# A change to a kernel

A Trainium2 kernel in raw Bass. Each change is traced through the code before it is run; then its result is given, and at the end why.

## The inputs

From the reference program:

~~~python
D_MODEL = 1024
BATCH = 1
SEQ = 256
DEPTH = 2
MEM_LEN = 256
EPS = 1e-6
Q_BLOCK = 128
A_HEADS = 8
A_QK_DIM = 64
A_V_DIM = 2 * A_QK_DIM
A_WIDTH = A_HEADS * A_V_DIM
B_WIDTH = D_MODEL // 2
CONV_W = 3
C_HEADS = 12
C_DIM = 128
C_WIDTH = C_HEADS * C_DIM
X_HEADS = 4
X_DIM = 128
X_WIDTH = X_HEADS * X_DIM
EVEN_MIX = A_WIDTH + B_WIDTH + X_WIDTH
ODD_MIX = C_WIDTH + X_WIDTH
EVEN_IN = 4 * A_WIDTH + 4 * B_WIDTH + 2 * X_WIDTH
ODD_IN = 4 * C_WIDTH + C_HEADS + 2 * X_WIDTH
N_EVEN = (DEPTH + 1) // 2
N_ODD = DEPTH // 2
HG_HEADS = 4
HG_DK = 128
HG_DV = 128
HG_WIDTH = HG_HEADS * HG_DK
HG_CHUNK = 32
CV_CH = D_MODEL - HG_HEADS * HG_DV
CV_K = 31
IN_COLS = 4 * HG_WIDTH + 2 * CV_CH
POOL_WINDOWS = (2, 4, 8, 16)
POOL_GROUPS = len(POOL_WINDOWS)
POOL_CH = D_MODEL // POOL_GROUPS
XA_HEADS = 4
XA_DH = D_MODEL // XA_HEADS
D_FF = -(-(8 * D_MODEL) // (3 * 256)) * 256
ALPHA = (2 * DEPTH) ** 0.25
BETA = (8 * DEPTH) ** -0.25
LN_EPS = 1e-5
RMS_EPS = 1e-6
def setup_inputs(seed=0):
    out = dict(first_inputs(seed))
    for name, value in second_inputs(seed + 1).items():
        if name != "x":
            out[name + "_2"] = value
    return out
def setup_inputs(seed=0):
    import zlib
    import numpy as np
    out = dict(_drawn_inputs(seed))
    spreads = {}
    factors = {'e_norm_g': 3.073,
     'e_a_q_norm_g': 8.0,
     'e_a_k_norm_g': 8.0,
     'e_a_out_norm_g': 7.713,
     'e_b_conv_b': 8.0,
     'e_x_q_norm_g': 8.0,
     'e_x_k_norm_g': 8.0,
     'e_mem_norm_g': 8.0,
     'o_norm_g': 8.0,
     'o_c_q_norm_g': 8.0,
     'o_c_k_norm_g': 8.0,
     'o_x_q_norm_g': 8.0,
     'o_x_k_norm_g': 8.0,
     'o_mem_norm_g': 8.0,
     'lb_param_2': 6.399,
     'mem_ln_g_2': 8.0,
     'mem_ln_b_2': 5.507,
     'hg_norm_g_2': 8.0,
     'cv_b_2': 64.0,
     'cv_ln_g_2': 200.0,
     'cv_ln_b_2': 200.0,
     'pool_scale_2': 8.0}
    for name, (base, spread) in spreads.items():
        noise = np.random.default_rng([zlib.crc32(name.encode()), seed]).standard_normal(out[name].shape)
        drawn = base * np.exp(spread * noise) if base else spread * noise
        out[name] = __import__('jax').numpy.asarray(drawn.astype(out[name].dtype))
    for name, factor in factors.items():
        out[name] = (out[name] * factor).astype(out[name].dtype)
    return out
~~~

## The kernel

This version passes the check below. Parts that the changes do not touch are left out, as marked.

~~~python
from contextlib import ExitStack
import numpy as np
import concourse.bass as bass
from concourse import mybir
F32 = mybir.dt.float32
F32R = mybir.dt.float32r
ALU = mybir.AluOpType
ACT = mybir.ActivationFunctionType
AX = mybir.AxisListType
P = 128
SEQ = 256
D = 1024
# ... lines 13 to 34 left out
UNIT0, BANK0 = {}, {}
_u = _k = 0
for _name, _kind, _n in PHASES:
    UNIT0[_name], BANK0[_name] = _u, _k
# ... lines 39 to 56 left out
HEADS = ([("A", h) for h in range(A_HEADS)] + [("X", h) for h in range(X_HEADS)]
# ... lines 58 to 69 left out
    phase, before, count, out_name = BESIDE[name]
# ... lines 71 to 81 left out
        return BANK0["e_beside"] + 2 * (hd // 4) + 2
    name, before, _, _ = BESIDE["o"]
    return BANK0[name] + before + 4 * (hd // 4) + 2
def z_unit(kind, hd):
    if kind in "AX":
        return BANK0["e_nat"] + 16
    name, before, _, _ = BESIDE["o"]
    z = hd // 2
    return BANK0[name] + before + (4 * (z // 2) + 2 + z % 2 if kind == "C" else C_HEADS + z) + 1
# ... lines 91 to 97 stand in the diff
    GCOL[_n] = _c
    _c += _r
for _n, _r in G2_ROWS:
    GCOL[_n] = _c
    _c += _r
G2_N = _c - 16
GCOL["cv_w"] = _c
G3_N = CV_K * 4
G_N = _c + G3_N
POWS = [("mem", 2), ("x", 2), ("mk_e", 8), ("aq", 32), ("ak", 32), ("xq_e", 8), ("h1", 2), ("mk_o", 8),
        ("cq", 24), ("ck_0", 16), ("ck_1", 8), ("xq_o", 8), ("mem2_0", 1), ("mem2_1", 1), ("hg", 8)]
# ... lines 109 to 111 left out
POW_AT, POW_N = {}, {}
_c = 0
for _i, (_n, _w) in enumerate(POWS):
    POW_AT[_n] = (_c, _w)
    POW_N[_n] = _i + 1
    _c += _w
POW_W = _c
TURNS = [("mem", 4), ("x", 4), ("h1", 4), ("h2", 4), ("mem2", 4), ("mix0", 4), ("xa0", 4), ("mix1", 4), ("xa1", 4)]
# ... lines 120 to 124 left out
def turned(name, groups=None):
    return TURN_AT[name] + (dict(TURNS)[name] if groups is None else groups)
# ... lines 127 to 145 left out
def build_program(nc, t, out):
    with ExitStack() as ctx:
        def sb(name, words, dt=F32):
            return ctx.enter_context(nc.sbuf_tensor(name, [P, words], dt))
        def sem(name):
            return ctx.enter_context(nc.semaphore(name))
# ... lines 152 to 158 left out
        nat = sb("nat", 14 * D)
        mkv = sb("mkv", 4 * D)
        att = sb("att", 4992)
        cst = sb("cst", C_N)
        gT = sb("gT", G_N)
        bc = sb("bc", 12)
        qs = sb("qs", 5)
        pow_in, pow_out = sb("pow_in", POW_W), sb("pow_out", POW_W)
# ... lines 167 to 171 left out
        bank = [ctx.enter_context(nc.psum_tensor(f"bank{i}", [P, 512], F32)) for i in range(8)]
# ... lines 173 to 187 left out
        def tv(ap):
            return ap.rearrange("p (k n) -> p k n", n=SEQ)
        hv = two(h[:, :], D)
        uh, ul, yh_, yl_ = tv(u_hi), tv(u_lo), tv(y_hi[:, :]), tv(y_lo[:, :])
        nrm = two(att[:, 0:2 * D], D)
        memA = tv(mkv[:, 2 * D:4 * D])
        MKT = tv(mkv[:, 0:D])
        MV = two(mkv[:, D:2 * D], 512)
        KT2 = tv(mkv[:, 0:2 * D])
        V2 = two(mkv[:, 2 * D:4 * D], D)
        def region(at, w):
            return two(nat[:, at:at + 2 * w], w)
        eQ, eK, eV, eZ = (region(2048 * i, D) for i in range(4))
        eXQ, eXZ = region(8192, 512), tv(nat[:, 9216:10240])
        eBH, eBC, eBB, eBZ = (tv(nat[:, 10240 + 1024 * i:11264 + 1024 * i]) for i in range(4))
        MKN = region(6144, 512)
        oQ, oK, oV = (region(3072 * i, 1536) for i in range(3))
        oZ = tv(nat[:, 9216:12288])
        oXQ, oXZ = region(12288, 512), tv(nat[:, 13312:14336])
        HA, HG, HQ, SF, SN = (tv(nat[:, 1024 * i:1024 * i + 1024]) for i in range(5))
        HV, GG = region(5120, 512), region(6144, 512)
        LF, HB, KT = (tv(nat[:, 7168 + 1024 * i:8192 + 1024 * i]) for i in range(3))
        KN, STM = region(0, 512), region(1024, 512)
        ON, SQ = region(3072, 512), region(4096, 512)
        STATE = nat[:, 10240:14336].rearrange("p (n w) -> p n w", w=512)
# ... lines 213 to 219 stand in the diff
        PSC = nat[:, 4096:5120]
        SG, HF = nat[:, 6144:7168], nat[:, 7168:8192]
        PM = nat[:, 8192:9728].rearrange("p (g n) -> p g n", n=384)
        PW = tv(nat[:, 9728:11776])
        PT_ = tv(att[:, 2 * D:4 * D])
        KT1 = tv(nat[:, 11776:13824])
        MLG, MLB = nat[:, 10240:11264], nat[:, 11264:12288]
        qk = [att[:, 512 * i:512 * i + 512] for i in range(2)]
        Sb = [att[:, 1024 + 768 * i:1792 + 768 * i] for i in range(2)]
        pT = [att[:, 2560 + 512 * i:3072 + 512 * i] for i in range(2)]
        ys = [att[:, 3584 + 512 * i:4096 + 512 * i] for i in range(2)]
        tp = att[:, 4608:4992]
        rows = nat[:, 13312:13696]
        msq = nat[:, 7168:8192]
# ... lines 234 to 250 left out
        lbs = small[:, 144:148]
        decay = small[:, 148:180]
        epsc = small[:, 180:181]
        w_landed = [sem("w_landed0"), sem("w_landed1")]
        hi_done, lo_done = sem("hi_done"), sem("lo_done")
        half_done, row0_done = sem("half_done"), sem("row0_done")
        bank_out = sem("bank_out")
        evacuated = sem("evacuated")
        x_in, cst_in, mem2_in = [sem("x_in0"), sem("x_in1")], sem("cst_in"), sem("mem2_in")
# ... lines 260 to 266 stand in the diff
        dve_step, act_step, pool_step = sem("dve_step"), sem("act_step"), sem("pool_step")
        gains_t, gains_ready = sem("gains_t"), sem("gains_ready")
        lam_sum, lam_exp = sem("lam_sum"), sem("lam_exp")
        nrm_ready = sem("nrm_ready")
        tT, tV, tL = sem("tT"), sem("tV"), sem("tL")
        memG_v, memG_ready = sem("memG_v"), sem("memG_ready")
        memA_in, ln_done, mem_ln_in = sem("memA_in"), sem("ln_done"), sem("mem_ln_in")
        mkn_ready, mk_t, mk_ready = sem("mkn_ready"), sem("mk_t"), sem("mk_ready")
        conv_ready, conv_hi, conv_lo = sem("conv_ready"), sem("conv_hi"), sem("conv_lo")
        qk_ready = sem("qk_ready")
        gate_ready = sem("gate_ready")
        h_ready = sem("h_ready")
        cf_split, cf_mm, cf_act, cf_dve, cum_mm, cum_ready = (
            sem(n) for n in ("cf_split", "cf_mm", "cf_act", "cf_dve", "cum_mm", "cum_ready"))
# ... lines 281 to 289 stand in the diff
        lb_exp, lb_sub = sem("lb_exp"), sem("lb_sub")
        h_split = sem("h_split")
        gate_part, gate_on, up_part, up_sum = (sem(n) for n in ("gate_part", "gate_on", "up_part", "up_sum"))
        pm_mm, pm_ev, pm_out, pw_scaled = sem("pm_mm"), sem("pm_ev"), sem("pm_out"), sem("pw_scaled")
        stored = sem("stored")
        block = ctx.enter_context(nc.Block())
        @block.sync
        def _(sp):
# ... lines 298 to 368 left out
            def row(r0, c, src, width=P):
                sp.dma_start(rows[r0:r0 + src.shape[0], c:c + width], src).then_inc(rows2_in, 16)
            row(0, P, t["e_b_conv_w"][0].rearrange("w (k p) -> (w k) p", p=P))
            row(12, P, t["e_b_conv_b"][0].rearrange("(k p) -> k p", p=P))
            for i, name in enumerate(("cv_b_2", "cv_ln_g_2", "cv_ln_b_2")):
                row(16 + 4 * i, P, t[name][0].rearrange("(k p) -> k p", p=P))
            row(28, P, t["lb_param_2"].rearrange("w (k p) -> (w k) p", p=P))
            for i, name in enumerate(("e_a_q_norm_g", "e_a_k_norm_g")):
                row(40 + i, P, t[name], 64)
                row(40 + i, P + 64, t[name], 64)
            for i, name in enumerate(("e_x_q_norm_g", "e_x_k_norm_g", "o_c_q_norm_g", "o_c_k_norm_g",
                                      "o_x_q_norm_g", "o_x_k_norm_g")):
                row(42 + i, P, t[name])
# ... lines 382 to 387 stand in the diff
            load(1, False, 4, t["e_w_mem_kv"][0][512:1024, 512:1024].rearrange("(k p) n -> p k n", p=P))
            w = t["e_w_in"][0]
            u = pairs(4, w, 0, 8)
            u = pairs(u, w, 6144, 2)
            u = pairs(u, w, 3072, 4)
            u = k8(u, w, 6656, 2)
            u = pairs(u, w, 2048, 4)
            u = k8(u, w, 4096, 8)
# ... lines 396 to 406 left out
            u = UNIT0["ab_t"]
# ... lines 408 to 432 left out
        def _(pe):
# ... lines 434 to 438 left out
            def k8_unit(slot, bk, xh, xl, wait_lo, wait_bank, fresh=None, between=None):
                for half in range(2):
                    if fresh is not None:
                        pe.wait_ge(tL, fresh[half])
# ... lines 443 to 445 left out
                    if half == 0 and wait_bank is not None:
                        pe.wait_ge(evacuated, wait_bank)
# ... lines 448 to 454 left out
            def row_unit(slot, part, banks, xh, xl, wait_lo, wait_bank, fresh=None, between=None):
                for half in range(2):
                    if fresh is not None:
                        pe.wait_ge(tL, fresh[half])
# ... lines 459 to 461 left out
                    for m in range(2):
                        if part == 0 and half == 0 and wait_bank is not None:
                            pe.wait_ge(evacuated, wait_bank + m)
# ... lines 465 to 500 left out
            def down_unit(slot, kt, wait_lo, first, last, banks=DOWN, wait_bank=None, between=None):
# ... lines 502 to 515 left out
                for half in range(2):
# ... lines 517 to 519 left out
                    for m in range(2):
                        xs = slice(P * m, P * m + P)
                        for n in range(2):
                            at = 2048 * slot + 1024 * half + 512 * n
                            if wait_bank is not None and half == 0 and m == 1 and n == 1:
                                pe.wait_ge(evacuated, wait_bank)
# ... lines 526 to 535 left out
            def turn_pairs(src, count, banks=(6, 7)):
                for _ in range(count):
                    n = turn_n[0]
                    turn_n[0] += 1
                    if n >= 4:
                        pe.wait_ge(tL, n - 1)
# ... lines 542 to 547 left out
            def turn_tile(src, m):
                for kh in range(2):
                    n = turn_n[0]
                    turn_n[0] += 1
                    pe.wait_ge(tL, n - 3)
# ... lines 553 to 572 left out
            def turn_mk(n):
                pe.wait_ge(mkn_ready, n)
                pe.wait_ge(tL, turn_n[0])
# ... lines 576 to 580 left out
            def st_turn_qk(g):
# ... lines 582 to 584 left out
                if hd == 0:
                    pe.wait_ge(qk_ready, {"A": 1, "X": 2, "C": 3, "Y": 5}[kind])
# ... lines 587 to 600 left out
            def st_scores(g):
# ... lines 602 to 605 left out
                if kind == "G":
                    pe.wait_ge(evacuated, BANK0["xq0" if g < 32 else "xq1"] + hd + 1)
                if kind in "XY" and hd == 0:
                    pe.wait_ge(mk_ready, 1 if kind == "X" else 2)
# ... lines 610 to 623 left out
                elif kind == "C":
                    b = bank[SC[pr]]
                    row = pick[0:12, hd:hd + 1].to_broadcast([12, P])
# ... lines 627 to 656 left out
            def st_values(g):
# ... lines 658 to 674 left out
                if kind in "AC" and hd % 2 == 0:
                    pe.wait_ge(evacuated, v_unit(kind, hd))
# ... lines 677 to 696 left out
            def attention(name):
                lo, hi = PASS[name]
                for s in range(lo, hi + LAG):
# ... lines 700 to 711 left out
                    elif kind == "DN":
                        if j == 0:
                            pe.wait_ge(evacuated, BANK0[phase] + before + count)
# ... lines 715 to 743 left out
            def ffn(name, layer):
# ... lines 745 to 754 left out
                def gate_up(off, lo_w, ev_w, up_w, fresh=None):
                    for half in range(2):
                        if fresh is not None:
                            pe.wait_ge(tL, fresh[half])
                        pe.wait_ge(lo_done, lo_w + half)
                        if half == 0:
                            pe.wait_ge(evacuated, ev_w)
# ... lines 762 to 779 left out
                def gate_up_tiles(lo_w, ev_w, up_w, fresh, between):
                    slots = (base % 2, (base + 1) % 2)
                    banks = ((0, 1), (6, 7))
                    pe.wait_ge(tL, fresh[0])
                    pe.wait_ge(evacuated, ev_w)
# ... lines 785 to 791 left out
                    pe.wait_ge(tL, fresh[1])
# ... lines 793 to 851 left out
                down_unit(u % 2, 2 * ((FFN_STEPS - 1) % 2), 2 * u + 1, False, True)
            pe.wait_ge(id_in, 16)
            pe.wait_ge(mrow_in, 16)
            pe.transpose(bank[5][:, 0:8], rows[0:8, 0:P], ident[0:8, 0:8]).then_inc(gains_t, 1)
            for m in range(2):
                pe.wait_ge(mem_in[m], 16)
            turn_pairs(nrm, 4, (6, 7, 2, 3))
            pe.wait_ge(rows_in, 16)
# ... lines 860 to 866 stand in the diff
            row_of("e_kv", 2, yh_, yl_)
            pe.wait_ge(nrm_ready, 2)
            pe.wait_ge(memA_in, 4)
            turn_pairs(nrm, 2)
            row_of("e_kv", 3, yh_, yl_, between=lambda: turn_pairs(nrm, 2))
            row_phase("e_nat", uh, ul, 4, fresh=tuple(turned("x", n + 1) for n in range(4)))
            turn_mk(1)
            row_phase("e_nat", uh, ul, 10, 4)
# ... lines 875 to 883 left out
            row_phase("o_kv", yh_, yl_, 2, 2)
            row_phase("o_nat", uh, ul, 6, fresh=tuple(turned("h1", n + 1) for n in range(4)))
# ... lines 886 to 889 left out
            for m in range(2):
                for k in range(8):
                    xs = slice(P * m, P * m + P)
# ... lines 893 to 926 left out
            def key_turn():
                pe.wait_ge(hg_k, 1)
# ... lines 929 to 931 left out
                mm.then_inc(hg_tr, 1)
            def chunk_scores():
# ... lines 934 to 937 left out
                mm.then_inc(hg_st, 1)
            def state_part(n):
                if n == 0:
                    pe.wait_ge(hg_kn, 1)
                    pe.wait_ge(evacuated, BANK0["ab_nat"] + 2)
                if n >= 2:
                    pe.wait_ge(hg_s, n - 1)
# ... lines 945 to 948 left out
                mm.then_inc(hg_ds, 1)
            def chunk_out(m):
                pe.wait_ge(hg_sm, 2)
# ... lines 952 to 954 left out
                for j in range(4):
# ... lines 956 to 958 left out
                    pe.wait_ge(hg_s, n)
# ... lines 960 to 963 left out
                mm.then_inc(hg_o, 1)
            def out_turn():
                pe.wait_ge(hg_y, 1)
# ... lines 967 to 970 left out
                mm.then_inc(hg_yt, 1)
# ... lines 972 to 991 left out
            pe.wait_ge(tL, turned("mem2"))
# ... lines 993 to 1000 left out
            pe.wait_ge(hg_sm, 2)
# ... lines 1002 to 1052 left out
        def _(act):
            steps = [0]
            def mark(ins):
                ins.then_inc(act_step, 1)
                steps[0] += 1
            def hi(slot, half, landed, free):
# ... lines 1059 to 1063 left out
                act.activation(w_hi[:, at:at + 1024], w_raw[:, at:at + 1024], ACT.Copy).then_inc(hi_done, 1)
            def step(u, evac, kappa, i=None, between=None, after=None, b=None):
                v = u + 2
                i_land, i_half = (16 * i, 4 * i) if i is not None else (0, 0)
                live = i is not None or v < UNITS
                if live:
                    hi(v % 2, 0, i_land + 16 * (v // 2 + 1), i_half + (2 * u + 1))
                if between is not None:
                    between()
                act.wait_ge(half_done, i_half + (2 * u + 2))
                if evac is not None:
                    evac(kappa % 2 if b is None else b)
                if after is not None:
                    after()
                if live:
                    hi(v % 2, 1, i_land + 16 * (v // 2 + 1), i_half + (2 * u + 2))
# ... lines 1080 to 1086 left out
            def copy_out(dst, col, func=ACT.Copy):
                def go(b):
                    act.activation(dst(col), two(bank[b][:, :], SEQ), func).then_inc(evacuated, 1)
                return go
# ... lines 1091 to 1105 left out
            def row_out(dst, col, func=ACT.Copy):
                def go(m, b):
                    to = dst[:, m, 512 * col:512 * col + 512] if isinstance(col, int) else dst[:, m, bass.ds(512 * col, 512)]
                    act.activation(to, bank[b][:, :], func).then_inc(evacuated, 1)
                return go
            def scaled_out(dst):
                at = POW_AT["mem"][0]
                def go(m, b):
                    act.activation(dst[:, m, :], bank[b][:, :], ACT.Copy, scale=pow_out[:, at + m:at + m + 1])\
                        .then_inc(evacuated, 1)
# ... lines 1116 to 1150 left out
            def t_dst(r):
                return lambda c: r[:, bass.ds(2 * c, 2), :] if not isinstance(c, int) else r[:, 2 * c:2 * c + 2, :]
            hi_n = [0]
            def turned_hi(dh, g, count, banks=(6, 7)):
                for _ in range(count):
# ... lines 1156 to 1158 left out
                    for j in range(2):
                        k = 2 * (n % 4) + j
                        ins = act.activation(dh[:, k, :], bank[banks[n % len(banks)]][:, SEQ * j:SEQ * j + SEQ], ACT.Copy,
                                             scale=gT[:, g + k:g + k + 1])
                    ins.then_inc(tV, 1)
            def tile_hi(dh, m, k0=0):
                for kh in range(2):
# ... lines 1166 to 1168 left out
                    act.activation(dh[:, k0 + 4 * kh:k0 + 4 * kh + 4, P * m:P * m + P], two(bank[TURN_BANKS[n % 4]][:, :], P),
                                   ACT.Copy).then_inc(tV, 1)
# ... lines 1171 to 1180 left out
            def mem_gain(k, col):
                act.activation(yh_[:, k, :], memA[:, k, :], ACT.Copy, scale=gT[:, col + k:col + k + 1]).then_inc(memG_v, 1)
            def mk_gain(n, col):
                act.wait_ge(mk_t, n)
                for j in range(2):
                    ins = act.activation(MKT[:, 2 * j:2 * j + 2, :], tv(bank[6 + j][:, :]), ACT.Copy,
                                         scale=gT[:, col:col + 1])
# ... lines 1188 to 1190 left out
            def st_qk(g):
# ... lines 1192 to 1199 left out
                if kind in "AC":
                    kg = GCOL["ak" if kind == "A" else "ck"]
                    ins = act.activation(qk[g % 2][:, SEQ:512], bank[TRB][:, SEQ:512], ACT.Copy,
                                         scale=gT[:, kg:kg + 1])
                ins.then_inc(a_qk, 1)
            def st_exp(g):
# ... lines 1206 to 1222 left out
                else:
                    for m in range(2):
                        cs = slice(SEQ * m, SEQ * m + SEQ)
                        ins = act.activation(Sb[p][:, cs], bank[SC[p]][:, cs], ACT.Exp, bias=nmax[p][:, m:m + 1],
                                             accum_out=rsum[p][:, m:m + 1])
                ins.then_inc(a_ex, 1)
            def st_copy_p(g):
# ... lines 1230 to 1233 left out
                act.activation(pT[g % 2][:, 0:n], bank[PTB][:, 0:n], ACT.Copy).then_inc(a_pe, 1)
            def st_square(g):
# ... lines 1236 to 1240 left out
                for m in range(2):
                    if m == 1 or g > 0:
                        act.wait_ge(act_step, steps[0])
                    ins = act.activation(tp[:, 256:384], bank[OB][:, P * m:P * m + P], ACT.Square,
                                         accum_out=ssq[g % 2][:, m:m + 1])
# ... lines 1246 to 1248 left out
            def st_y_hi(g):
# ... lines 1250 to 1260 left out
                act.activation(y_hi[:, SEQ * k0:SEQ * (k0 + n)], src[:, 0:SEQ * n], ACT.Copy,
                               scale=qs[:, 4:5] if kind == "A" else 1.0).then_inc(a_yh, 1)
# ... lines 1263 to 1290 left out
            def cross(layer):
                q, o, g = f"xq{layer}", f"xo{layer}", PASS[f"x{layer}"][0]
                def query(j, between=None, after=None):
                    def scaled(b):
                        act.activation(XQT[:, 2 * j:2 * j + 2, :], tv(bank[b][:, :]), ACT.Copy,
                                       scale=float(SEQ) ** -0.5).then_inc(evacuated, 1)
# ... lines 1297 to 1314 left out
            def ffn(name, layer):
# ... lines 1316 to 1322 left out
                def gate(par, count):
                    act.wait_ge(evacuated, kb - hs + count)
# ... lines 1325 to 1360 left out
            act.dma_start(rows[32:40, 0:P], t["e_norm_g"][0].rearrange("(k p) -> k p", p=P)).then_inc(rows_in, 16)
            act.wait_ge(gains_t, 1)
            act.activation(gT[:, 0:8], bank[5][:, 0:8], ACT.Copy).then_inc(gains_ready, 1)
# ... lines 1364 to 1371 left out
            for n, b in enumerate((6, 7, 2, 3)):
                act.wait_ge(tL, n + 1)
                act.activation(memA[:, 2 * n:2 * n + 2, :], tv(bank[b][:, :]), ACT.Copy).then_inc(memA_in, 1)
            act.wait_ge(gains_t, 2)
            act.activation(gT[:, 8:16], bank[4][:, 0:8], ACT.Copy).then_inc(gains_ready, 1)
# ... lines 1377 to 1381 left out
            act.activation(gT[:, 16:G_N], bank[5][:, 0:G_N - 16], ACT.Copy).then_inc(gains_ready, 1)
# ... lines 1383 to 1403 left out
            act.activation(yh_[:, 8:12, :], eBC, ACT.Copy).then_inc(conv_hi, 1)
# ... lines 1405 to 1411 left out
            kv_beside_turn("o_kv", "o_norm_g")
            kv_rest("o_kv")
            row_stream("o_nat", 0, 6, oQ)
            mk_gain(2, GCOL["oxk"])
# ... lines 1416 to 1423 left out
            for j in range(OUT_TAIL, 7):
                step(UNIT0["o_out"] + j, None, None)
            for m in range(2):
                tile_hi(uh, m)
            step(UNIT0["o_out"] + 7, None, None)
            step(UNIT0["ab_t"], copy_out(t_dst(HA), 0), BANK0["ab_t"])
            def gate_out():
                act.wait_ge(half_done, 2 * UNIT0["ab_t"] + 4)
                copy_out(t_dst(HG), 0, ACT.Sigmoid)((BANK0["ab_t"] + 1) % 2)
            turn_step(UNIT0["ab_t"] + 1, lambda: tile_hi(yh_, 0, 8), gate_out, lambda: tile_hi(yh_, 1, 8))
            step(UNIT0["ab_t"] + 2, copy_out(t_dst(HA), 1), BANK0["ab_t"] + 2)
            step(UNIT0["ab_t"] + 3, copy_out(t_dst(HG), 1, ACT.Sigmoid), BANK0["ab_t"] + 3)
            for j in range(2):
                def forget(b, j=j):
                    act.activation(SF[:, 2 * j:2 * j + 2, :], tv(bank[b][:, :]), ACT.Sigmoid)
                    act.activation(SN[:, 2 * j:2 * j + 2, :], tv(bank[b][:, :]), ACT.Sigmoid,
                                   scale=-1.0).then_inc(evacuated, 1)
                step(UNIT0["ab_t"] + 4 + j, forget, BANK0["ab_t"] + 4 + j)
            act.wait_ge(hg_f, 1)
            act.wait_ge(evacuated, BANK0["ab_t"] + 6)
            for f in range(4):
                ins = act.activation(LF[:, f, :], SF[:, f, :], ACT.Ln, scale=oml[:, f:f + 1], bias=lb[:, f:f + 1])
            ins.then_inc(hg_ln, 1)
            step(UNIT0["ab_t"] + 6, copy_out(t_dst(HQ), 0), BANK0["ab_t"] + 6)
            act.wait_ge(hg_b, 1)
            act.activation(SF, HB, ACT.Exp)
# ... lines 1450 to 1460 stand in the diff
                    ins = act.activation(DIAG[i % 2][:, P * f:P * f + P], ident, ACT.Copy, scale=gT[:, w:w + 1])
                ins.then_inc(diag_ready, 1)
            def keys_out():
                act.wait_ge(hg_tr, 1)
                for m in range(2):
                    ins = act.activation(KN[:, m, :], bank[2 + m][:, :], ACT.Copy)
                ins.then_inc(hg_kn, 1)
# ... lines 1468 to 1477 stand in the diff
            row_of("ab_nat", 1, row_out(HV, 0), keys_out)
            for i in range(CV_PE):
                diagonals(i)
            row_of("ab_nat", 2, None)
            row_of("ab_nat", 3, row_out(GG, 0, ACT.Silu))
            among("xk0", 0, copy_out(t_dst(KT2), 0))
            among("xk0", 1, copy_out(t_dst(KT2), 1), lambda: chunk_out(0))
            among("xk0", 2, copy_out(t_dst(KT2), 2), lambda: chunk_out(1))
            among("xk0", 3, copy_out(t_dst(KT2), 3))
# ... lines 1487 to 1489 left out
            def deviation():
                act.wait_ge(cv_var, 1)
                act.activation(CR, bank[7][:, 0:SEQ], ACT.Sqrt, bias=epsc, scale=1.0 / B_W).then_inc(cv_sd, 1)
            row_of("xv0", 3, row_out(V2, 1), deviation)
            for f in range(4):
                act.wait_ge(cv_x, f + 1)
                g, b = GCOL["cv_ln_g_2"] + f, GCOL["cv_ln_b_2"] + f
                act.activation(CA[:, f, :], CA[:, f, :], ACT.Silu, scale=gT[:, g:g + 1], bias=gT[:, b:b + 1])\
                    .then_inc(cv_v, 1)
            for j in range(4):
                step(UNIT0["ab_out"] + j, None, None)
            for layer in range(2):
                if layer == 1:
                    row_stream("xv1", 0, 2, V2)
                    for c in range(4):
                        act.wait_ge(pm_mm, c + 1)
                        act.activation(PT_[:, 2 * c:2 * c + 2, :], tv(bank[2 + c][:, :]), ACT.Copy).then_inc(pm_ev, 1)
                    row_of("xv1", 2, None)
                    row_turn("xv1", 3, row_out(V2, 1), lambda: tile_hi(uh, 0), lambda: tile_hi(uh, 1))
                else:
                    beside_norm("xk1a", t_dst(KT1))
                cross(layer)
                if layer == 0:
                    beside_norm("xk1b", t_dst(KT1[:, 4:8, :]))
# ... lines 1514 to 1518 left out
        def _(pool):
# ... lines 1520 to 1523 left out
            def power(name):
                at, w = POW_AT[name]
                pool.wait_ge(pow_asked, POW_N[name])
                pool.tensor_tensor(pow_out[:, at:at + w], pow_in[:, at:at + w], mhalf[:, 0:w], ALU.pow)\
                    .then_inc(pow_done, 1)
            power("mem")
            pool.dma_start(bc[:, :], t["o_c_forget_b"].to_broadcast([P, 12])).then_inc(bc_in, 16)
            pool.dma_start(tp[:, 0:256], t["e_a_lambda"].rearrange("l a b -> l (a b)").to_broadcast([P, 256]))\
                .then_inc(lam_in, 16)
            for name in ("x", "mk_e", "aq", "ak", "xq_e"):
                power(name)
            for g in range(A_HEADS):
                pool.wait_ge(a_sq, g + 1)
                pool.tensor_scalar(ssq[g % 2], ssq[g % 2], 1.0 / P, EPS, ALU.mult, ALU.add).then_inc(pool_step, 1)
# ... lines 1538 to 1540 left out
            pool.dma_start(cf_raw.rearrange("p (k n) -> p k n", n=12),
                           t["o_w_in"][0][:, 6144:6156].rearrange("(k p) n -> p k n", p=P)).then_inc(cf_in, 16)
            for name in ("h1", "mk_o", "cq", "ck_0", "ck_1", "xq_o"):
                power(name)
            for n, (ap, name) in enumerate(((MLG, "mem_ln_g_2"), (MLB, "mem_ln_b_2"))):
                pool.wait_ge(a_yl, 24 + n)
                pool.dma_start(ap, t[name].rearrange("(a d) -> a d", a=1).to_broadcast([P, D])).then_inc(mem_ln_in, 16)
            pool.wait_ge(a_yl, 28)
            pool.dma_start(two(att[:, 0:2 * D], D), t["mem_2"][0].rearrange("(m p) n -> p m n", p=P))\
# ... lines 1550 to 1557 stand in the diff
            behind = {"xa0": ("xq0", 2), "ffn0": ("ffn0", 4), "xa1": ("xq1", 2), "ffn1": ("ffn1", 4)}
            def ln_rows(i, g, b):
                if i:
                    pool.wait_ge(ln_done, 2 * i)
                if LNS[i] in behind:
                    after_unit(*behind[LNS[i]])
                pool.dma_start(LNG, g.to_broadcast([P, D])).then_inc(ln_in, 16)
                pool.dma_start(LNB, b.to_broadcast([P, D])).then_inc(ln_in, 16)
            def row_of(name, layer):
                return t[name][layer:layer + 1, :]
            pool.wait_ge(hg_yl, 1)
            for i, name in enumerate(LNS):
                what = {"mix": "mix", "xa0": "xa", "xa1": "xa", "ffn": "ffn"}[name[:3]]
                ln_rows(i, row_of(f"ln_{what}_g_2", int(name[-1])), row_of(f"ln_{what}_b_2", int(name[-1])))
                if name == "ffn0":
# ... lines 1573 to 1577 left out
                    pool.dma_start(PSC, t["pool_scale_2"].to_broadcast([P, D])).then_inc(pool_in, 16)
# ... lines 1579 to 1581 left out
        def _(v):
            steps = [0]
            def mark(ins):
                ins.then_inc(dve_step, 1)
                steps[0] += 1
            def wait_own():
                v.wait_ge(dve_step, steps[0])
# ... lines 1589 to 1591 left out
            def lo(slot, half, ready):
                v.wait_ge(hi_done, ready)
                at = 2048 * slot + 1024 * half
                v.tensor_tensor(w_lo[:, at:at + 1024], w_raw[:, at:at + 1024],
                                w_hi[:, at:at + 1024].bitcast(F32), ALU.subtract).then_inc(lo_done, 1)
# ... lines 1597 to 1686 left out
            def turned_lo(dh, dl, g, count, banks=(6, 7)):
                for _ in range(count):
# ... lines 1689 to 1696 left out
                    ins.then_inc(tL, 1)
            def tile_lo(dh, dl, m, k0=0):
                for kh in range(2):
# ... lines 1700 to 1703 left out
                    v.tensor_tensor(dl[:, ks, ts], two(bank[TURN_BANKS[n % 4]][:, :], P), dh[:, ks, ts].bitcast(F32),
                                    ALU.subtract).then_inc(tL, 1)
            def mem_lo(k, n):
                g = GCOL["o_mem_norm_g"] + k
                v.wait_ge(memG_v, n + 1)
                v.scalar_tensor_tensor(yl_[:, k, :], memA[:, k, :], gT[:, g:g + 1], yh_[:, k, :].bitcast(F32),
                                       ALU.mult, ALU.subtract).then_inc(memG_ready, 1)
# ... lines 1711 to 1726 left out
            def lo_of(u, half):
                lo(u % 2, half, 2 * u + 1 + half)
# ... lines 1729 to 1802 left out
            def st_y(g):
# ... lines 1804 to 1806 left out
                v.wait_ge(evacuated, z_unit(kind, hd))
# ... lines 1808 to 1824 left out
            def st_y_lo(g):
# ... lines 1826 to 1829 left out
                if kind == "A":
                    v.scalar_tensor_tensor(y_lo[:, s], bank[YTB][:, 0:SEQ], qs[:, 4:5], y_hi[:, s].bitcast(F32),
                                           ALU.mult, ALU.subtract).then_inc(a_yl, 1)
                    return
                src = bank[OB] if kind == "G" else ys[g % 2]
                v.tensor_tensor(y_lo[:, s], src[:, 0:SEQ * n], y_hi[:, s].bitcast(F32), ALU.subtract).then_inc(a_yl, 1)
            def gated_conv(part):
                cw, cb = GCOL["e_b_conv_w"], GCOL["e_b_conv_b"]
                if part == 0:
                    v.wait_ge(evacuated, BANK0["e_beside"] + 10)
# ... lines 1840 to 1852 left out
                else:
                    v.wait_ge(evacuated, BANK0["e_beside"] + 12)
# ... lines 1855 to 1858 left out
            def attention(name):
                lo_, hi_ = PASS[name]
                for s in range(lo_, hi_ + LAG):
# ... lines 1862 to 1872 left out
                    if name == "o" and s == lo_:
                        v.wait_ge(evacuated, BANK0[phase] + before)
# ... lines 1875 to 1882 left out
            def cross(layer):
                q, o, g = UNIT0[f"xq{layer}"], UNIT0[f"xo{layer}"], PASS[f"x{layer}"][0]
                def two_ahead(u, h=None):
                    lo_of(u + 2, 0)
                    if h is not None and h < 4:
                        st_combine(g + h)
                    if h is not None and h >= 2:
                        st_y_lo(g + h - 2)
                    lo_of(u + 2, 1)
# ... lines 1892 to 1902 left out
            def ffn(name, layer):
# ... lines 1904 to 1910 left out
                def gate_in(par, count):
                    v.wait_ge(gate_part, count)
                    both(SG, par, (0, 1)).then_inc(evacuated, 1)
# ... lines 1914 to 1957 left out
            def finish_hidden(par, count, to=None):
# ... lines 1959 to 1964 left out
                v.tensor_tensor(y_lo[:, s], f, y_hi[:, s].bitcast(F32), ALU.subtract).then_inc(h_split, 1)
# ... lines 1966 to 1978 left out
            v.wait_ge(lam_in, 16)
# ... lines 1980 to 2021 left out
            v.wait_ge(evacuated, 2)
# ... lines 2023 to 2028 left out
            v.wait_ge(evacuated, kb + 4)
# ... lines 2030 to 2033 left out
            v.wait_ge(evacuated, kb + 8)
# ... lines 2035 to 2039 left out
            v.wait_ge(evacuated, kb + 10)
# ... lines 2041 to 2046 left out
            v.tensor_tensor(yl_[:, 8:12, :], eBC, yh_[:, 8:12, :].bitcast(F32), ALU.subtract).then_inc(conv_lo, 1)
# ... lines 2048 to 2066 left out
            v.wait_ge(evacuated, BANK0["o_kv"] + 2)
# ... lines 2068 to 2073 left out
            v.tensor_tensor(cf_lo[:, :], cf_raw, cf_hi[:, :].bitcast(F32), ALU.subtract).then_inc(cf_split, 1)
            stream("o_nat", 0, 6)
            kb = BANK0["o_nat"]
            v.wait_ge(evacuated, kb + 6)
# ... lines 2078 to 2081 left out
            v.wait_ge(evacuated, kb + 10)
            head_norm(oK[:, :, 0:1024], att[:, 0:2048], 8, P, "ck_0")
            v.wait_ge(cf_mm, 1)
            v.wait_ge(bc_in, 16)
# ... lines 2086 to 2097 left out
            v.tensor_tensor(cfl, cft, cfl, ALU.subtract).then_inc(cf_dve, 1)
# ... lines 2099 to 2101 left out
            v.wait_ge(evacuated, kb + 12)
# ... lines 2103 to 2116 left out
                tile_ask(nrm, "mem2", m)
# ... lines 2118 to 2126 left out
            for m in range(2):
                norm_tile(nrm, "mem2", m, MLG, MLB).then_inc(nrm_ready, 1)
            stream("ab_t", 0, 1)
            lo_of(UNIT0["ab_t"] + 3, 0)
            for m in range(2):
                tile_lo(yh_, yl_, m, 8)
            lo_of(UNIT0["ab_t"] + 3, 1)
            def up(g):
                v.wait_ge(evacuated, BANK0["ab_t"] + 2 * g + 2)
                wait_own()
                fs = slice(2 * g, 2 * g + 2)
                mark(v.tensor_tensor(UP[:, fs, 30:], HA[:, fs, :], HG[:, fs, :], ALU.mult))
                done(up_ready)
            tap, tap_step = [0, 0], [0, 0, 0, 0]
            def taps(g, n):
                for _ in range(n):
                    k = tap[g]
                    if k >= CV_K - CV_PE:
                        return
                    tap[g] += 1
                    for f in (2 * g, 2 * g + 1):
                        wcol = GCOL["cv_w"] + 4 * k + f
                        ws = gT[:, wcol:wcol + 1]
                        if k == 0:
                            b = GCOL["cv_b_2"] + f
                            mark(v.tensor_scalar(CA[:, f, :], UP[:, f, 0:SEQ], ws, gT[:, b:b + 1], ALU.mult, ALU.add))
                        else:
                            v.wait_ge(dve_step, tap_step[f])
                            mark(v.scalar_tensor_tensor(CA[:, f, :], UP[:, f, k:k + SEQ], ws, CA[:, f, :],
                                                        ALU.mult, ALU.add))
                        tap_step[f] = steps[0]
            def two_ahead(u, first=None, second=None):
                lo_of(u + 2, 0)
                if first is not None:
                    first()
                lo_of(u + 2, 1)
                if second is not None:
                    second()
            def scans():
                v.wait_ge(hg_ln, 1)
# ... lines 2167 to 2183 stand in the diff
                hm = cst[:, C_HG:C_HG + P].rearrange("p (a b) -> p a b", a=1).to_broadcast([P, 4, P])
                for m in range(2):
                    v.tensor_tensor(STM[:, m, :].rearrange("p (a b) -> p a b", b=P),
                                    bank[4 + m][:, :].rearrange("p (a b) -> p a b", b=P), hm, ALU.mult).then_inc(hg_sm, 1)
            def state(n):
                v.wait_ge(hg_ds, n + 1)
                b = bank[6 + n % 2]
                if n == 0:
                    v.tensor_copy(STATE[:, 1, :], b[:, :]).then_inc(hg_s, 1)
                    return
                v.wait_ge(hg_s, n)
                for f in range(4):
                    s = slice(P * f, P * f + P)
# ... lines 2197 to 2218 stand in the diff
                wait_own()
# ... lines 2220 to 2229 stand in the diff
                wait_own()
                for j in range(2):
                    mark(v.tensor_tensor(CA[:, 2 * j:2 * j + 2, :], CA[:, 2 * j:2 * j + 2, :], tv(bank[4 + j][:, :]), ALU.add))
                done(conv_ready)
            tu, nu, ku, vu = (UNIT0[n] for n in ("ab_t", "ab_nat", "xk0", "xv0"))
            mark(v.memset(UP, 0.0))
            up(0)
            taps(0, 2)
            two_ahead(tu + 2, lambda: taps(0, 2))
            taps(0, 1)
            two_ahead(tu + 3, lambda: taps(0, 2))
            up(1)
# ... lines 2242 to 2253 stand in the diff
            two_ahead(nu + 1, lambda: taps(0, 1))
            masked_scores()
            state(0)
            lo_of(nu + 4, 0)
            taps(0, 2)
            state(1)
            lo_of(nu + 4, 1)
            taps(1, 2)
            state(2)
            lo_of(nu + 5, 0)
            taps(0, 2)
            state(3)
            lo_of(nu + 5, 1)
            taps(1, 2)
            state(4)
            lo_of(ku + 2, 0)
# ... lines 2270 to 2281 stand in the diff
            taps(0, 2)
            two_ahead(vu, lambda: taps(1, 4))
            taps(0, 2)
            lo_of(vu + 3, 0)
            y_low()
            taps(0, CV_K)
            lo_of(vu + 3, 1)
            taps(1, CV_K)
            conv_sum()
# ... lines 2291 to 2294 left out
            mark(v.tensor_tensor(CA, CA, CR.rearrange("p (a b) -> p a b", a=1).to_broadcast([P, 4, SEQ]), ALU.subtract))
# ... lines 2296 to 2306 left out
            mark(v.tensor_copy(yh_[:, 4:8, :], CA))
            wait_own()
            v.tensor_tensor(yl_[:, 4:8, :], CA, yh_[:, 4:8, :].bitcast(F32), ALU.subtract).then_inc(conv_lo, 1)
# ... lines 2310 to 2379 left out
~~~

## The check

Each version is built for the chip and then run in the instruction-level simulator with its race detector on. The run must end, and the outputs must be finite and agree with the reference within bounds. A version can fail by a data race, a semaphore race, a deadlock, NaN or inf, wrong values, a read of memory that it has not written, or a refusal by the build. The simulator fills memory that was never written with NaN and refuses most reads of bytes that still belong to an earlier tile.

## Change 1, to the kernel above

~~~diff
--- before.py
+++ after.py
@@ -91,7 +91,7 @@
 G1_ROWS = [("e_mem_norm_g", 8), ("e_norm_g", 8)]
 G2_ROWS = [("e_b_conv_w", 12), ("e_b_conv_b", 4), ("cv_b_2", 4), ("cv_ln_g_2", 4), ("cv_ln_b_2", 4),
            ("lb_param_2", 12), ("aq", 1), ("ak", 1), ("exq", 1), ("exk", 1), ("cq", 1), ("ck", 1),
-           ("oxq", 1), ("oxk", 1), ("ag", 1), ("o_norm_g", 8), ("o_mem_norm_g", 8)]
+           ("oxq", 1), ("oxk", 1), ("ag", 1), ("o_norm_g", 8), ("o_mem_norm_g", 8), ("hg_norm_g_2", 4)]
 GCOL = {}
 _c = 0
 for _n, _r in G1_ROWS:
@@ -213,7 +213,6 @@
         UP = att[:, 0:4 * (SEQ + 30)].rearrange("p (k n) -> p k n", n=SEQ + 30)
         CA, CS = tv(att[:, 1152:2176]), tv(att[:, 2176:3200])
         CR = att[:, 3200:3456]
-        HGB = att[:, 3456:3968]
         DIAG = [att[:, 3968 + 512 * i:4480 + 512 * i] for i in range(2)]
         LNG, LNB = nat[:, 0:D], nat[:, D:2 * D]
         XQT = tv(nat[:, 2048:4096])
@@ -260,7 +259,7 @@
         mem_in, id_in = [sem("mem_in0"), sem("mem_in1")], sem("id_in")
         rows2_in, ff_a, ff_b = sem("rows2_in"), sem("ff_a"), sem("ff_b")
         mrow_in, first_in = sem("mrow_in"), sem("first_in")
-        rows_in, bc_in, lam_in, hgb_in = sem("rows_in"), sem("bc_in"), sem("lam_in"), sem("hgb_in")
+        rows_in, bc_in, lam_in = sem("rows_in"), sem("bc_in"), sem("lam_in")
         cf_in, pool_in, ln_in = sem("cf_in"), sem("pool_in"), sem("ln_in")
         init_done = sem("init_done")
         pow_asked, pow_done = sem("pow_asked"), sem("pow_done")
@@ -281,9 +280,9 @@
         a_tr, a_qk, a_sc, a_mx, a_ex, a_pn, a_pt, a_pe, a_pv, a_sq, a_rp, a_yn, a_yt, a_yh, a_yl = (
             sem(n) for n in ("a_tr", "a_qk", "a_sc", "a_mx", "a_ex", "a_pn", "a_pt", "a_pe", "a_pv",
                              "a_sq", "a_rp", "a_yn", "a_yt", "a_yh", "a_yl"))
-        hg_f, hg_ln, hg_b, hg_e, hg_k, hg_tr, hg_kn, hg_st, hg_sm, hg_ds, hg_s, hg_o, hg_on, hg_y, hg_yt, \
+        hg_f, hg_ln, hg_b, hg_e, hg_k, hg_tr, hg_kn, hg_st, hg_sm, hg_ds, hg_s, hg_o, hg_on, hg_sq, hg_y, hg_yt, \
             hg_yh, hg_yl = (sem("hg_" + n) for n in ("f", "ln", "b", "e", "k", "tr", "kn", "st", "sm", "ds",
-                                                      "s", "o", "on", "y", "yt", "yh", "yl"))
+                                                      "s", "o", "on", "sq", "y", "yt", "yh", "yl"))
         cv_mu, cv_c, cv_var, cv_sd, cv_x, cv_v = (sem("cv_" + n) for n in ("mu", "c", "var", "sd", "x", "v"))
         up_ready = sem("up_ready")
         diag_ready, diag_used = sem("diag_ready"), sem("diag_used")
@@ -382,6 +381,7 @@
             row(48, P, t["e_a_out_norm_g"])
             for i, name in enumerate(("o_norm_g", "o_mem_norm_g")):
                 row(49 + 8 * i, P, t[name][0].rearrange("(k p) -> k p", p=P))
+            row(65, P, t["hg_norm_g_2"][0].rearrange("(k p) -> k p", p=P))
             row(0, 2 * P, t["cv_w_2"][0].rearrange("w o (k p) -> (w o k) p", p=P))
             load(0, False, 2, t["e_w_mem_kv"][0][0:512, 512:1024].rearrange("(k p) n -> p k n", p=P))
             sp.dma_start(hv[:, 1], t["x"][0][P:SEQ, :]).then_inc(x_in[1], 16)
@@ -860,7 +860,7 @@
             pe.transpose(bank[4][:, 0:8], rows[32:40, 0:P], ident[32:40, 32:40]).then_inc(gains_t, 1)
             for j in range(2):
                 row_of("e_kv", j, yh_, yl_, fresh=(turned("mem", 2 * j + 1), turned("mem", 2 * j + 2)))
-            pe.wait_ge(rows2_in, 16 * 20)
+            pe.wait_ge(rows2_in, 16 * 21)
             pe.transpose(bank[5][:, 0:G2_N], rows[0:G2_N, P:2 * P], ident[0:G2_N, 0:G2_N])
             pe.transpose(bank[5][:, G2_N:G2_N + G3_N], rows[0:G3_N, 2 * P:384], ident[0:G3_N, 0:G3_N])\
                 .then_inc(gains_t, 1)
@@ -1450,11 +1450,11 @@
             act.activation(KT, HB, ACT.Exp, scale=-1.0)
             act.activation(decay, HB.rearrange("p k (n c) -> p (k n) c", c=HG_CHUNK)[:, :, HG_CHUNK - 1], ACT.Exp)\
                 .then_inc(hg_e, 1)
+            step(UNIT0["ab_t"] + 7, copy_out(t_dst(HQ), 1), BANK0["ab_t"] + 7)
             for f in range(4):
                 ins = act.activation(SN[:, f, :], SN[:, f, :], ACT.Copy, scale=oml[:, f:f + 1])
             act.wait_ge(hg_b, 2)
             act.activation(LF, LF, ACT.Exp).then_inc(hg_e, 1)
-            step(UNIT0["ab_t"] + 7, copy_out(t_dst(HQ), 1), BANK0["ab_t"] + 7)
             def diagonals(i):
                 for f in range(4):
                     w = GCOL["cv_w"] + 4 * (CV_K - CV_PE + i) + f
@@ -1468,10 +1468,17 @@
             def chunk_out(m):
                 act.wait_ge(hg_o, m + 1)
                 act.activation(ON[:, m, :], bank[2 + m][:, :], ACT.Copy).then_inc(hg_on, 1)
+                at = POW_AT["hg"][0] + 4 * m
+                for f in range(4):
+                    fs = slice(P * f, P * f + P)
+                    ins = act.activation(SQ[:, m, fs], bank[2 + m][:, fs], ACT.Square, accum_out=pow_in[:, at + f:at + f + 1])
+                ins.then_inc(hg_sq, 1)
             def y_hi_out():
                 act.wait_ge(hg_yt, 1)
-                for j in range(2):
-                    act.activation(yh_[:, 2 * j:2 * j + 2, :], tv(bank[2 + j][:, :]), ACT.Copy).then_inc(hg_yh, 1)
+                for f in range(4):
+                    g = GCOL["hg_norm_g_2"] + f
+                    act.activation(yh_[:, f, :], bank[2 + f // 2][:, SEQ * (f % 2):SEQ * (f % 2) + SEQ], ACT.Copy,
+                                   scale=gT[:, g:g + 1]).then_inc(hg_yh, 1)
             def among(phase, j, evac, between=None, after=None):
                 step(UNIT0[phase] + j, evac, BANK0[phase] + j, between=between, after=after)
             row_of("ab_nat", 0, None)
@@ -1550,8 +1557,6 @@
                 .then_inc(mem2_in, 16)
             power("mem2_0")
             power("mem2_1")
-            pool.wait_ge(tL, turned("mem2"))
-            pool.dma_start(HGB, t["hg_norm_g_2"].to_broadcast([P, 512])).then_inc(hgb_in, 16)
             power("hg")
             def after_unit(name, j):
                 pool.wait_ge(half_done, 2 * (UNIT0[name] + j) + 2)
@@ -2167,17 +2172,19 @@
                 for f in range(4):
                     mark(v.tensor_tensor_scan(HB[:, f, :], cst[:, C_SCAN:C_SCAN + SEQ], LF[:, f, :], 0.0, ALU.mult, ALU.add))
                 done(hg_b)
+            def chunk_rest():
                 hb4 = HB.rearrange("p k (n c) -> p (k n) c", c=HG_CHUNK)
                 lf4 = LF.rearrange("p k (n c) -> p (k n) c", c=HG_CHUNK)
                 mark(v.tensor_tensor(lf4, hb4[:, :, HG_CHUNK - 1:HG_CHUNK].to_broadcast([P, 32, HG_CHUNK]), hb4,
                                      ALU.subtract))
                 done(hg_b)
             def decayed():
+                v.wait_ge(hg_e, 1)
+                v.wait_ge(evacuated, BANK0["ab_t"] + 8)
+                mark(v.tensor_tensor(HQ, HQ, SF, ALU.mult))
                 v.wait_ge(hg_e, 2)
                 mark(v.tensor_tensor(LF, LF, SN, ALU.mult))
                 mark(v.tensor_tensor(KT, KT, SN, ALU.mult))
-                v.wait_ge(evacuated, BANK0["ab_t"] + 8)
-                mark(v.tensor_tensor(HQ, HQ, SF, ALU.mult))
                 done(hg_k)
             def masked_scores():
                 v.wait_ge(hg_st, 1)
@@ -2197,22 +2204,16 @@
                     ins = v.scalar_tensor_tensor(STATE[:, n + 1, s], STATE[:, n, s], decay[:, 8 * f + n:8 * f + n + 1],
                                                  b[:, s], ALU.mult, ALU.add)
                 ins.then_inc(hg_s, 1)
-            def gate_scale():
-                v.wait_ge(hgb_in, 16)
-                v.wait_ge(evacuated, BANK0["ab_nat"] + 4)
-                mark(v.tensor_tensor(GG, GG, HGB.rearrange("p (a b) -> p a b", a=1).to_broadcast([P, 2, 512]), ALU.mult))
             hg_at, hg_w = POW_AT["hg"]
             def out_squares():
-                v.wait_ge(hg_on, 2)
-                mark(v.tensor_tensor(SQ, ON, ON, ALU.mult))
-                wait_own()
+                v.wait_ge(hg_sq, 2)
                 o = pow_in[:, hg_at:hg_at + hg_w]
-                mark(v.tensor_reduce(o, nat[:, 4096:5120].rearrange("p (a b) -> p a b", b=P), AX.X, ALU.add))
-                wait_own()
                 mark(v.tensor_scalar(o, o, 1.0 / P, EPS, ALU.mult, ALU.add))
                 ask("hg")
             def out_norm():
                 v.wait_ge(pow_done, POW_N["hg"])
+                v.wait_ge(hg_on, 2)
+                v.wait_ge(evacuated, BANK0["ab_nat"] + 4)
                 on3 = nat[:, 3072:4096].rearrange("p (a b) -> p a b", b=P)
                 r3 = pow_out[:, hg_at:hg_at + hg_w].rearrange("p (a b) -> p a b", b=1).to_broadcast([P, 8, P])
                 mark(v.tensor_tensor(on3, on3, r3, ALU.mult))
@@ -2220,10 +2221,11 @@
                 mark(v.tensor_tensor(ON, ON, GG, ALU.mult))
                 done(hg_y)
             def y_low():
-                v.wait_ge(hg_yh, 2)
-                for j in range(2):
-                    ins = v.tensor_tensor(yl_[:, 2 * j:2 * j + 2, :], tv(bank[2 + j][:, :]),
-                                          yh_[:, 2 * j:2 * j + 2, :].bitcast(F32), ALU.subtract)
+                for f in range(4):
+                    g = GCOL["hg_norm_g_2"] + f
+                    v.wait_ge(hg_yh, f + 1)
+                    ins = v.scalar_tensor_tensor(yl_[:, f, :], bank[2 + f // 2][:, SEQ * (f % 2):SEQ * (f % 2) + SEQ],
+                                                 gT[:, g:g + 1], yh_[:, f, :].bitcast(F32), ALU.mult, ALU.subtract)
                 ins.then_inc(hg_yl, 1)
             def conv_sum():
                 v.wait_ge(diag_used, CV_PE)
@@ -2242,12 +2244,15 @@
             two_ahead(tu + 4, lambda: taps(1, 2))
             taps(1, 2)
             two_ahead(tu + 5, lambda: taps(1, 2))
-            taps(1, 2)
             scans()
-            two_ahead(tu + 6, lambda: taps(1, 1))
+            lo_of(tu + 8, 0)
+            chunk_rest()
+            lo_of(tu + 8, 1)
+            taps(1, 3)
+            lo_of(tu + 9, 0)
             taps(0, 1)
+            lo_of(tu + 9, 1)
             decayed()
-            two_ahead(tu + 7)
             taps(1, 2)
             two_ahead(nu, lambda: taps(0, 2))
             taps(1, 2)
@@ -2270,12 +2275,11 @@
             taps(0, 2)
             state(5)
             lo_of(ku + 2, 1)
-            gate_scale()
-            taps(1, 1)
+            taps(1, 4)
             state(6)
             two_ahead(ku + 1, lambda: taps(0, 3), lambda: taps(1, 3))
-            two_ahead(ku + 2, lambda: taps(0, 4), lambda: taps(1, 3))
-            out_squares()
+            two_ahead(ku + 2, lambda: taps(0, 4), out_squares)
+            taps(1, 3)
             lo_of(ku + 5, 0)
             out_norm()
             lo_of(ku + 5, 1)
~~~

### Trace

1. The hunks, in order.
- `G2_ROWS` gains `("hg_norm_g_2", 4)`: `G2_N`, `GCOL["cv_w"]`, `G_N`, `gT`, `bank[5]`.
- `HGB` (`att[:, 3456:3968]`) and `hgb_in` are removed; `hg_sq` is added.
- SP adds `row(65, P, ...)` on `rows2_in`; PE waits for `16 * 21`.
- ACT: `step(ab_t + 7)` moves ahead of the `SN` scaling and the `hg_b >= 2` wait.
- ACT `chunk_out` adds four `Square` activations from `bank[2 + m]` into `SQ`, accumulating into `pow_in`, then `hg_sq`.
- ACT `y_hi_out`: four scaled copies, `hg_yh` counts to 4.
- Pool loses `wait_ge(tL, turned("mem2"))` and the `HGB` DMA.
- DVE: `scans` is split into `scans` and `chunk_rest`; `decayed` is reordered; `gate_scale` is removed; `out_squares` waits on `hg_sq`; `out_norm` gains two waits; `y_low` applies the gain.
- DVE schedule: `lo_of`, `taps` and `out_squares` are moved.

2. Gain rows. G2 held 12+4+4+4+4+12 = 40 rows, nine single rows, and 16 more: 65. It now holds 69, and `row(65, ...)` fills rows 65 to 68, so `rows[0:69, P:2P]` is fully written. The column is `GCOL = 16 + 65 = 81`, and `gT[:, 16:G_N]` copies `bank[5]` column 65 to `gT` column 81. `G2_N + G3_N` = 69 + 124 = 193 columns fit one bank. DMAs on `rows2_in`: 1+1+3+1+4+6+1+2+1 (new) +1 = 21, which equals `16 * 21`.

3. The gain's meaning. The old code multiplied `GG` by the 512-wide gain along the free axis. After PE's turn, chunk f of `bank[2 + f // 2]` holds channels 128f to 128f+127 on partitions, as the old `tv(bank[2 + j])` into `yh_[:, 2j:2j+2]` shows. The rearrange `(k p) -> k p` puts channel 128f+p at partition p of column 81+f. The low part is `bank * g - yh_`, the form of `mem_lo`, with one PSUM tensor input. The arithmetic agrees.

4. `SQ` is `nat[:, 4096:5120]`, which is `SN`. ACT now writes it after `hg_o >= m + 1`. Are the readers of `SN` finished? The last are the two multiplies in `decayed`, ended by `done(hg_k)`; PE's `key_turn` waits on `hg_k`, `keys_out` yields `hg_kn`, `state_part(0)` waits on it, and `chunk_out` on PE waits on `hg_s`. That chain orders the write.

5. `pow_in` columns of "hg": m=0 writes `at+0..3`, m=1 `at+4..7`, the order (m, f) of the old reduce and of `on3`. DVE reads them after `hg_sq >= 2`; each increment is on the fourth activation of its group, as in `st_exp`'s group of `accum_out` writes. Sum of squares over 128 columns, then `1/P` and `EPS`: unchanged. `out_norm` reads `ON` after `hg_on >= 2` and `GG` after `evacuated >= BANK0["ab_nat"] + 4`, both waits carried over from the removed code.

6. `bank[2 + m]` reuse after the `Square` reads. `out_turn` writes banks 2 and 3 after `hg_y`, which follows `out_norm`, which follows `out_squares` and its `hg_sq >= 2`. PE's `chunk_out(1)` writes bank 3 while ACT reads bank 2: different banks. Closed by `hg_sq`.

7. Deadlock around `ab_t + 7`. ACT's step needs `half_done >= 2(tu+7)+2`, so PE needs the low halves of unit tu+7, issued by `two_ahead(tu + 5)` before `scans`. `lo_of(tu+8, 0)` needs `hi` from `step(tu+6)`, which ACT issues before `hg_b >= 1`; `chunk_rest` then gives `hg_b = 2`. `lo_of(tu+9, *)` needs both `hi` calls of `step(tu+7)`, which come after `hg_b >= 1` only. `decayed` needs `hg_e = 2`, reachable once `chunk_rest` is done. All of units tu+8 and tu+9 keep both halves. No cycle forms.

8. `decayed`. `SF` (Exp of `HB`) is read after `hg_e >= 1`, which sits on the later `decay` activation; `HQ` after `evacuated >= +8`. `SN` scaling and `LF` Exp precede the second `hg_e`. `chunk_rest` overwrites `LF` after `done(hg_b)` of the scans; the body of `done` is left out, but the two pieces were adjacent before and are now further apart. ACT's `SN` in-place scale follows the `evacuated >= +6` wait. These close.

9. Taps. `taps` returns at `CV_K - CV_PE` and the final `taps(0, CV_K)`, `taps(1, CV_K)` finish the rest, so moved counts change no sum. The Pool wait on `tL` guarded only the `HGB` DMA; `power("hg")` has its own `pow_asked` wait. The moved `out_squares` needs ACT's `chunk_out(1)` inside `among("xk0", 2)`, after `hi(ku+4, 0)` and before `hi(ku+4, 1)`. DVE's `lo_of(ku+4, 1)` precedes `out_squares` and needs only ACT progress and PE's unit ku+2, whose low halves were issued earlier; nothing there waits on `ask("hg")`.

10. `y_hi_out` against `y_low`, by bank. PE's single `hg_yt` releases ACT, which reads:
- f=0: bank 2, columns 0:256, `hg_yh` = 1
- f=1: bank 2, columns 256:512, `hg_yh` = 2
- f=2: bank 3, columns 0:256, `hg_yh` = 3
- f=3: bank 3, columns 256:512, `hg_yh` = 4

DVE runs `v.wait_ge(hg_yh, f + 1)` and reads the same slice. At f=0 it waits for 1 only and reads bank 2 on all 128 partitions, while ACT's f=1 copy reads bank 2 next. At f=2 it waits for 3 and reads bank 3 while ACT's f=3 copy reads bank 3. The old `hg_yh >= 2` meant both banks were finished by ACT.

11. Does another wait order DVE's f=0 read behind ACT's f=1 read? Just before `y_low()` stands `lo_of(vu + 3, 0)`, which waits on `hi_done` for `hi(vu+3, 0)`, the first action of ACT's step for unit vu+1. The call of `y_hi_out` lies in lines 1487 to 1489, left out. The printed patterns place such calls in `between` (`row_of("xv0", 3, ..., deviation)`, `row_of("ab_nat", 1, ..., keys_out)`), and `step` issues `between` after the first `hi`. DVE's schedule is paired the same way elsewhere: `lo_of(x, 0)`, the special item, `lo_of(x, 1)`. On the printed lines, the only wait that names ACT's bank reads is `hg_yh >= f + 1`, and it leaves f=1 and f=3 of ACT free.

12. Is a read against a read harmful? The Trainium skill, "PSUM — Partial Sum Buffer", states that a ScalarE read and a VectorE read of one bank and quadrant at once raise a collision, even on disjoint columns, and that the readers mostly get wrong data. Here both cover all four quadrants of bank 2, then bank 3. The passing code avoids the pattern: `turned_hi` increments `tV` only after both halves of a bank. So the two pairs in step 10 are unordered PSUM bank conflicts.

13. Weighing. Counts, layout, `SQ` aliasing and the semaphore chains close. The `Square` with `accum_out` from PSUM and the scaled copy are legal forms, so the build should accept the kernel. The remaining fault is the unordered ACT and DVE access to bank 2 (and bank 3) in `y_hi_out` and `y_low`. It could be closed only if `y_hi_out` were issued before `hi(vu+3, 0)`, which no printed line shows. The forecast is a PSUM bank conflict reported as a data race.

Verdict before the run: it fails with a data race (chance of passing: 25 in 100).

### Result

The version failed with a data race.

~~~text
PsumBankConflict: PSUM bank conflict (core 0): DVE READ(bank2) and the earlier Activation READ(bank2) both use PSUM bank 2, partitions 0-31, and nothing orders them: the earlier instruction is Activation instruction #571 and engine DVE is only synchronized with Activation instructions through #570.
Prior Instruction I-8672 : ACT Activation out=[dt.float32r@y_hi_set+256:[[4096, 128], [1, 256]]] in=[dt.float32@bank2_set+256:[[512, 128], [1, 256]], 0, dt.float32@gT_set+82:[[209, 128], [1, 1]], 0] func=ActivationFunctionType.Copy  update:S[hg_yh]++1
Current Instruction I-11076 : DVE TensorScalarPtr wait:S[hg_yh]>=1 out=[dt.float32r@y_lo_set:[[4096, 128], [1, 256]]] in=[dt.float32@bank2_set:[[512, 128], [1, 256]], dt.float32@gT_set+81:[[209, 128], [1, 1]], dt.float32@y_hi_set:[[4096, 128], [1, 256]]] op0=AluOpType.mult reverse0=False op1=AluOpType.subtract reverse1=False apply_transpose=False is_tensor_scalar_addr=False is_scalar_tensor_tensor=True is_tensor_tensor_scan=False negate_second_output=False 
~~~

## Trying a fix

Step 10 found this fault: I-11076 is `y_low` at f=0, waiting for `hg_yh>=1`; I-8672, Activation #571, is `y_hi_out` at f=1, also reading bank 2. Each wait must cover both ACT reads of the bank: 2, then 4, which also mends f=2.

~~~diff
--- before.py
+++ after.py
@@ -2224,5 +2224,5 @@
                 for f in range(4):
                     g = GCOL["hg_norm_g_2"] + f
-                    v.wait_ge(hg_yh, f + 1)
+                    v.wait_ge(hg_yh, 2 * (f // 2) + 2)
                     ins = v.scalar_tensor_tensor(yl_[:, f, :], bank[2 + f // 2][:, SEQ * (f % 2):SEQ * (f % 2) + SEQ],
                                                  gT[:, g:g + 1], yh_[:, f, :].bitcast(F32), ALU.mult, ALU.subtract)
~~~

The waits become 2, 2, 4, 4, so DVE opens bank 2 or bank 3 only after both ACT reads of it. ACT issues the four copies without waiting for DVE between them, so no cycle arises. The counts stay at four, and `hg_yl` still follows every copy. What remains is a later fault hidden by this stop, in the convolution tail or a left-out reader of `hg_yh`; that seems unlikely. Chance of passing: 88 in 100.

The patched version passed the check.

The patched version passed. The run confirms the cause, and the patch cures the fault at bank 2 and at its twin, bank 3; the bank 3 pair never failed on its own, so its part of the line is not separately proven, and the patched version was not run on a chip. Given up is only DVE's read of a bank's first half beside ACT's copy of the second; the two banks can still overlap.

## Why change 1 failed

The rule is that of the Trainium skill, "PSUM — Partial Sum Buffer": ScalarE and VectorE may not access one bank and quadrant at once, even as two reads of disjoint columns. Before the change, one ACT copy read a whole bank and `v.wait_ge(hg_yh, 2)` covered both copies, so every ACT read in `y_hi_out` was finished before DVE opened either bank.

On a chip the harm comes whenever the two reads overlap: that page reports a `PSUM_COLLISION` error with status 1004 and mostly wrong data for the colliding readers.

The trace in hindsight. Steps 10 and 12 decided the case, and both hold. The row length 209 of `gT` in the message is 16 + 69 + 124, as step 2's counts give. Step 11 left open where the left-out call of `y_hi_out` stands; the message settles that no left-out wait orders the pair. Steps 4, 6, 8 and 9 leaned on left-out bodies, among them `done` and PE's functions. The patched version changes only the wait and passes, which supports those steps in the simulator only.

To carry over. When one engine's access to a PSUM bank is split into pieces with one increment each, check that another engine's access to the same bank and quadrant, read or write, is ordered before or after every piece, for example by a wait that counts the last one, and not only against the piece whose result it consumes.
